# A change to a kernel

A Trainium2 kernel in Tile. Each change is traced through the code before it is run; then its result is given, and at the end why.

## The inputs

From the reference program:

~~~python
D_MODEL = 1024
BATCH = 1
SEQ = 256
DEPTH = 1
GRID_W = 64
CTX_LEN = 256
HG_DIM = 128
HG_WIDTH = D_MODEL // 2
HG_HEADS = HG_WIDTH // HG_DIM
MLP_WIDTH = D_MODEL - HG_WIDTH
MLP_HEADS = 4
MLP_DIM = MLP_WIDTH // MLP_HEADS
MLP_CHUNK = 128
SCAN_CHUNK = 32
MIX_WIDTH = HG_WIDTH + MLP_WIDTH
PROJ_WIDTH = 5 * HG_WIDTH + 2 * MLP_WIDTH
D_FF = 2816
CONV_W = 3
EPS = 1e-6
PLE_DIM = 256
BRANCH_WIDTH = D_MODEL // 2
N_BRANCH = 3
FOX_HEAD_DIM = 64
FOX_HEADS = BRANCH_WIDTH // FOX_HEAD_DIM
FOX_WIDTH = FOX_HEADS * FOX_HEAD_DIM
FOX_BLOCK = 128
SC_WIDTH = BRANCH_WIDTH
SC_KERNEL = 3
DN_HEAD_DIM = 128
DN_HEADS = BRANCH_WIDTH // DN_HEAD_DIM
DN_WIDTH = DN_HEADS * DN_HEAD_DIM
DN_CONV = 4
DN_CHUNK = 64
D_FF_2 = 128 * ((8 * D_MODEL // 3 + 127) // 128)
FFN_CONV = 3
IN_SIZES = (3 * FOX_WIDTH, FOX_HEADS, 3 * SC_WIDTH, 3 * DN_WIDTH, DN_HEADS, DN_HEADS, DN_WIDTH, N_BRANCH * D_MODEL)
IN_WIDTH = sum(IN_SIZES)
_drawn_inputs = setup_inputs
def setup_inputs(seed=0):
    out = dict(first_inputs(seed))
    for name, value in second_inputs(seed + 1).items():
        if name != "x":
            out[name + "_2"] = value
    return out
def setup_inputs(seed=0):
    import zlib
    import numpy as np
    out = dict(_drawn_inputs(seed))
    spreads = {}
    factors = {'ctx': 8.0,
     'c_ctx': 8.0,
     'hg_norm': 2.909,
     'sgu_norm_g': 2.85,
     'sgu_norm_b': 8.0,
     'b_spatial': 2.812,
     'conv_b': 8.0,
     'g_mix_2': 2.927,
     'fox_q_gain_2': 132.15,
     'fox_k_gain_2': 200.0,
     'dn_norm_gain_2': 34.179,
     'g_ffn_2': 14.934,
     'g_ple_2': 200.0,
     'w_ple_gate_2': 24.336,
     'p_2': 8.0,
     'b_fox_f_2': 6.396,
     'w_ple_2': 8.0}
    for name, (base, spread) in spreads.items():
        noise = np.random.default_rng([zlib.crc32(name.encode()), seed]).standard_normal(out[name].shape)
        drawn = base * np.exp(spread * noise) if base else spread * noise
        out[name] = __import__('jax').numpy.asarray(drawn.astype(out[name].dtype))
    for name, factor in factors.items():
        out[name] = (out[name] * factor).astype(out[name].dtype)
    return out
~~~

## The kernel

This version passes the check below. Parts that the changes do not touch are left out, as marked.

~~~python
from itertools import chain
import numpy as np
import concourse.bass as bass
from concourse import mybir
F32 = mybir.dt.float32
F32R = mybir.dt.float32r
I32 = mybir.dt.int32
AF = mybir.ActivationFunctionType
ALU = mybir.AluOpType
AX = mybir.AxisListType
PSUM = bass.MemoryType.PSUM
EPS = 1e-6
# ... lines 13 to 19 left out
VEC = {}
# ... lines 21 to 36 left out
    at = lambda name, n=128, i=0: t[:, CST[name] + i : CST[name] + i + n]
# ... lines 38 to 58 left out
def interleave(main, fill, ratio=1.0):
    owed = 0.0
    alive = True
    for _ in main:
        owed += ratio
        while alive and owed >= 1.0:
            owed -= 1.0
            alive = next(fill, StopIteration) is not StopIteration
    for _ in fill:
        pass
class Net:
# ... lines 70 to 74 left out
    def plan_weights(self):
# ... lines 76 to 81 left out
        for j, n in enumerate(self.ada_after):
# ... lines 83 to 86 left out
            for _ in range(n):
                i = next(ada)
# ... lines 89 to 119 left out
        self.raw, self.split = {}, {}
# ... lines 121 to 125 left out
    def _load(self):
        key, ap, _ = self.plan[self.loaded]
        n = ap.shape[1]
        t = self.place.pop(key)() if key in self.place else self.wraw.tile([128, n], F32, tag="raw", name="raw")
        self.nc.sync.dma_start(t[:], ap)
        self.raw[key] = t
# ... lines 132 to 134 left out
    def _split(self):
# ... lines 136 to 139 left out
        if sp:
# ... lines 141 to 147 left out
            for at in range(0, n, 1024):
                c = slice(at, min(n, at + 1024))
                more = self.extra is not None and key[0] in self.extra[0] and key[1] % 2
                whi, wlo = self.extra[1:] if more else (self.whi, self.wlo)
# ... lines 152 to 175 left out
        mm = self.nc.tensor.matmul
        mm(ps, wh, xh, start=start, stop=False)
        mm(ps, wl, xh, start=False, stop=False)
        mm(ps, wh, xl, start=False, stop=stop)
# ... lines 180 to 188 left out
    def product(self, ps, parts, b0, K, xh, xl, tok=slice(0, 256)):
# ... lines 190 to 192 left out
    def panel(self, key, xh, xl, look=1):
        parts = self.weights(key, look)
        ps = self.pm.tile([128, 2, 256], F32, tag="mm", name="ps")
# ... lines 196 to 203 left out
    def two_wide(self, keys, xh, xl, n, mid):
        parts = [self.weights(key, 2 - i) for i, key in enumerate(keys)]
        ps = [[self.pm.tile([128, n], F32, tag="mm", name="psw") for _ in range(2)] for _ in keys]
# ... lines 207 to 218 left out
    def two_panels(self, keys, xh, xl, mid=None):
        parts = [self.weights(key, 2 - i) for i, key in enumerate(keys)]
        ps = [self.pm.tile([128, 2, 256], F32, tag="mm", name="ps") for _ in keys]
# ... lines 222 to 234 left out
    def panels(self, name, n, xh, xl):
        first = self.two_panels([(name, 0), (name, 1)], xh, xl)
        for j in range(n):
            yield j, first[j] if j < 2 else self.panel((name, j), xh, xl)
    def tokens(self, parts, xh, xl, b):
        ps = self.pm.tile([128, 256], F32, tag="mm", name="psv")
# ... lines 241 to 261 left out
    def token_sums(self, acc):
        st = self.pc.tile([128, 2], F32, tag="ch", name="st")
# ... lines 264 to 268 left out
    def rstd(self, acc, n):
        r = self.small.tile([128, 2], F32, tag="rstd", name="r")
        self.rsqrt(r[:], self.token_sums(acc)[:], n)
        return r
    def factor(self, acc, func=None):
        r = self.rstd(acc, 1024)
        if func is not None:
            self.table(func, r[:, 0:1])
        return self.keep(self.spread(r))
    def keep(self, ps):
        t = self.small.tile([128, 256], F32, tag="bcs", name="bcs", bufs=1)
        self.nc.scalar.copy(t[:], ps[:])
        return t
    def spread(self, cols):
        nc = self.nc
        dg = self.small.tile([128, 256], F32, tag="diag", name="dg", bufs=1)
        for b in range(2):
            nc.vector.tensor_scalar(dg[:, b * 128 : b * 128 + 128], self.eye, cols[:, b : b + 1], None, ALU.mult)
        ps = self.pc.tile([128, 256], F32, tag="ch", name="bc")
        nc.tensor.matmul(ps[:], self.ones, dg[:], start=True, stop=True)
        return ps
    def square_add(self, acc, x, first, gain=1.0, pool=None):
        nc = self.nc
        if first:
# ... lines 293 to 297 left out
    def hilo(self, hi, lo, x, by=None):
        self.nc.scalar.copy(hi, x)
        (by or self.nc.vector).tensor_tensor(lo, x, hi.bitcast(F32), ALU.subtract)
    def norm_split(self, x, bc, gain, hh, hl, shift=None, ks=range(8)):
        nc = self.nc
        for k in ks:
            h = self.small.tile([128, 256], F32, tag="h", name="h")
            nc.vector.scalar_tensor_tensor(h[:], x[:, k], gain[:, k : k + 1], bc[:], ALU.mult, ALU.mult)
            if shift is None:
                self.hilo(hh[:, k], hl[:, k], h[:])
            else:
                sh = shift[:, k : k + 1]
                nc.scalar.activation(hh[:, k], h[:], AF.Identity, bias=sh)
                nc.vector.scalar_tensor_tensor(hl[:, k], h[:], sh, hh[:, k].bitcast(F32), ALU.add, ALU.subtract)
    def build(self):
        tc, nc, A = self.tc, self.nc, self.A
        from contextlib import ExitStack
        with ExitStack() as es:
# ... lines 316 to 320 left out
            self.hp = pool("h", 1)
            self.extra = None
            self.pm, self.pc = pool("pm", 4, space=PSUM), pool("pc", 4, space=PSUM)
            self.plan_weights()
            x = self.res.tile([128, 8, 256], F32, tag="x", name="x")
            nc.sync.dma_start(x[:].rearrange("p k t -> p (k t)"), A["xT"])
            vec = self.cpool.tile([128, NV], F32, name="vec")
            first = VEC["norm_ffn"]
            nc.sync.dma_start(vec[:, 0:first], A["vec"][:, 0:first])
            self.V = lambda name, n, at=0: vec[:, VEC[name] + at : VEC[name] + at + n]
            cst = self.cpool.tile([128, NC], F32, name="cst")
            nc.sync.dma_start(cst[:, 0:272], A["cst"][:, 0:272])
            self.also["in1", 3] = [(vec[:, first:NV], A["vec"][:, first:NV]), (cst[:, 272:NC], A["cst"][:, 272:NC])]
            C = lambda name, n=128: cst[:, CST[name] : CST[name] + n]
            self.eye, self.ones, self.low, self.triu = C("eye"), C("ones"), C("low"), C("triu")
            self.ones_low = C("ones", 256)
            self.lev = lambda n: C("lev6") if n == 6 else cst[:, CST["lev"] + 64 * n : CST["lev"] + 64 * n + 64]
            self.eye_c = cst[:, CST["lev"] + 384 : CST["lev"] + 448]
            self.ind = cst[:, CST["ind"] : CST["ind"] + 64]
            self.fold = cst[:, CST["fold"] : CST["fold"] + 16]
            self.eps = self.cpool.tile([128, 1], F32, name="eps")
            nc.vector.memset(self.eps[:], EPS)
            self.rows = self.cpool.tile([128, NR], F32, name="rows")
            self.also["in1", 6] = [(self.rows[:], A["rows"])]
            self.mod = self.cpool.tile([128, 48], F32, name="mod")
            x1 = self.mixer1(x)
            x2 = self.ffn1(x1)
            x3 = self.mixer2(x2)
            with tc.tile_pool(name="ple", bufs=1) as P, tc.tile_pool(name="plew", bufs=2) as W2:
                p = P.tile([128, 2, 256], F32, name="p")
                nc.scalar.dma_start(p[:].rearrange("p k t -> p (k t)"), A["pT"])
                ph = P.tile([128, 2, 256], F32R, name="ph")
                pl = P.tile([128, 2, 256], F32R, name="pl")
                self.hilo(ph[:], pl[:], p[:])
                x4 = self.ffn2(x3)
                self.ple(x4, P, W2, ph, pl)
    def mixer1(self, x):
        tc, nc, A, V = self.tc, self.nc, self.A, self.V
        ctxp = tc.tile_pool(name="mix1", bufs=1)
        P = ctxp.__enter__()
        work = tc.tile_pool(name="mix1w", bufs=2)
        W2 = work.__enter__()
        ctx = []
        def ctx_tile():
            ctx.append(P.tile([128, 8, 256], F32, tag="ctx", name="ctx"))
            return ctx[0][:].rearrange("p k t -> p (k t)")
        self.also["in1", 2] = [(ctx_tile, A["ctxT"])]
        sgu = P.tile([128, 1024], F32, name="sgu")
        wsp = P.tile([128, 4, 128], F32, name="wsp")
        bsp = P.tile([1, 512], F32, name="bsp")
        bs = P.tile([33, 512], F32R, name="bs")
        nc.gpsimd.memset(bs[:].bitcast(F32), 0.0)
        one = P.tile([33, 128], F32R, name="one")
        nc.gpsimd.memset(one[:].bitcast(F32), 1.0)
        self.also["in1", 5] = [(sgu[:], A["sgu"]), (wsp[:].rearrange("p h q -> p (h q)"), A["w_sp"]), (bsp[:], A["b_sp"])]
        self.home["in1", 1] = [[(P, "gv"), (P, "ug")], [(P, "S"), (P, "f1")]]
        for k, tag in enumerate(("K", "Kc", "vt", "ctx")):
            self.place["ada", k] = lambda tag=tag: P.tile([128, 2048], F32, tag=tag, name="ada0")
        cs = P.tile([128, 8, 32], F32, name="cs")
        nc.vector.memset(cs[:], 0.0)
        self.table(AF.Silu, self.eps[:])
        def squares(t):
            acc = [self.small.tile([128, 256], F32, tag="acc", name="acc") for _ in range(2)]
            for k in range(8):
                self.square_add(acc[k % 2][:], t[:, k], k < 2, 1.0, W2)
            return acc
        def ada0(t):
            w = self.weights(("ada", t), t < 7) if t else w0
            ps = self.pc.tile([128, 256], F32, tag="ch", name="psa")
            for k in range(8):
                j = 32 * (k % 4)
                nc.tensor.matmul(ps[j : j + 32], cs[:, k], w[:, 256 * k : 256 * k + 256], start=k < 4, stop=k >= 4, tile_position=(0, j))
            r = W2.tile([128, 256], F32, tag="w", name="adar", bufs=5)
            nc.scalar.copy(r[:], ps[:])
            yield
            pt = self.pc.tile([128, 2, 2], F32, tag="ch", name="pta")
            for m in range(2):
                nc.tensor.matmul(pt[:, m], r[:, 128 * m : 128 * m + 128], self.fold[:, 0:2], start=True, stop=True)
            nc.vector.tensor_tensor(view(modc[:, 0, t : t + 1], [[16, 2], [8, 2]]), view(pt[:, 0, 0:1], [[1, 2], [2, 2]]),
                                    view(V("b_ada", 1, t), [[0, 2], [8, 2]]), ALU.add)
# ... lines 401 to 407 stand in the diff
                    nc.tensor.matmul(ps[32 * j : 32 * j + 32], cs[:, k], w[:, 512 * j : 512 * j + 512],
                                     start=k == 0, stop=k == 7, tile_position=(0, 32 * j))
                if k < 7:
                    yield
            r = W2.tile([128, 512], F32, tag="w", name="adar", bufs=5)
            nc.scalar.copy(r[:], ps[:])
            pt = self.pc.tile([128, 4, 4], F32, tag="ch", name="pta")
            for m in range(4):
                nc.tensor.matmul(pt[:, m], r[:, 128 * m : 128 * m + 128], view(self.eye, [[32, 4]]), start=True, stop=True)
            nc.vector.tensor_tensor(self.mod[:, 16 * g : 16 * g + 16].rearrange("p (j m) -> p m j", j=4), pt[:],
                                    V("b_ada", 16, 16 * g).rearrange("p (j m) -> p m j", j=4), ALU.add)
            yield
        modc = P.tile([128, 2, 16], F32, name="modc")
        A1 = P.tile([128, 2, 8], F32, name="A1")
        hh, hl = self.pair(0)
        hc, lc = self.pair(1)
        def gates(j):
            g, d = divmod(j - 2, 2)
            f = fs[g]
            parts = self.weights(("in1", j))
            tiles = [self.pm.tile([128, 512], F32, tag="mm", name="psf") for _ in range(2)]
            for c, h, l in ((slice(0, 256), hh, hl), (slice(256, 512), hc, lc)):
                for m in range(2):
                    self.product(tiles[m][:, c], parts, 8 * m, 8, h, l)
                yield
            for m, ps in enumerate(tiles):
                at = (2 * g + m) * 256
                c = slice(at, at + 256)
                nc.scalar.activation(f[:, d, m * 256 : m * 256 + 256], ps[:, 0:256], AF.Sigmoid)
                nc.scalar.activation(K[:, d, c], ps[:, 0:256], AF.Sigmoid, scale=-1.0)
                fc = W2.tile([128, 256], F32, tag="fc", name="fc")
                nc.scalar.activation(fc[:], ps[:, 256:512], AF.Sigmoid)
                nc.scalar.activation(Kc[:, d, c], ps[:, 256:512], AF.Sigmoid, scale=-1.0)
                if d == 0:
                    rev = view(fc[:, 255:256], [[-1, 256]])
                    nc.vector.tensor_tensor_scan(rev, rev, rev, 1.0, ALU.mult, ALU.min)
                    nc.vector.tensor_tensor(Kc[:, d, at : at + 255], Kc[:, d, at : at + 255], fc[:, 1:256], ALU.mult)
                else:
                    nc.vector.tensor_tensor_scan(fc[:], fc[:], fc[:], 1.0, ALU.mult, ALU.min)
                    nc.vector.tensor_tensor(Kc[:, d, at + 1 : at + 256], Kc[:, d, at + 1 : at + 256], fc[:, 0:255], ALU.mult)
        def queries(g, ps):
            sg = W2.tile([128, 2, 256], F32, tag="w", name="sg", bufs=5)
            nc.scalar.activation(sg[:], ps[:], AF.Sigmoid)
            q = qt[:, g * 512 : g * 512 + 512]
            nc.vector.scalar_tensor_tensor(q, ps[:].rearrange("p a b -> p (a b)"), HD,
                                           sg[:].rearrange("p a b -> p (a b)"), ALU.mult, ALU.mult)
        def values(j, dst, blocks, func):
            parts = self.weights(("in1", j))
            half = (j % 2) * 256
            for b in range(blocks):
                ps = self.tokens(parts, hh, hl, b) if b < 2 else self.tokens(parts, hc, lc, b - 2)
                nc.scalar.activation(dst[:, b, half : half + 256], ps[:], func)
        def gla(g):
            at = g * 512
            f = fs[g]
            q = qt[:, at : at + 512]
            sg = S[:, 4 * g : 4 * g + 4]
            mul = lambda o, a, b: nc.vector.tensor_tensor(o, a, b, ALU.mult)
            ksum = W2.tile([128, 512], F32, tag="w", name="ksum", bufs=5)
            nc.vector.tensor_tensor(ksum[:], K[:, 0, at : at + 512], K[:, 1, at : at + 512], ALU.add)
            ps = self.pc.tile([128, 4, 128], F32, tag="ch", name="pss")
            for i in range(4):
                c = slice(i * 128, i * 128 + 128)
                nc.tensor.matmul(ps[:, i], ksum[:, c], q[:, c], start=True, stop=True)
            mul(sg, ps[:], view(self.eye, [[0, 4], [1, 128]]))
            mul(Q[:, 0, at : at + 512], q, f[:, 1])
            mul(Q[:, 1, at : at + 512], q, f[:, 0])
            yield
            tot = [f[:, 0], f[:, 1]]
            for n in range(8):
                B = 1 << n
                nb = 512 // (2 * B)
                kx = W2.tile([128, 512], F32, tag="w", name="kx", bufs=5)
                nc.scalar.copy(view(kx[:, 0:1], [[2 * B, nb], [B, 2], [1, B]]),
                               view(K[:, 0, at : at + 1], [[2 * B, nb], [1024 + B, 2], [1, B]]))
                ps = self.pc.tile([128, 4, 128], F32, tag="ch", name="pss")
                for i in range(4):
                    if n < 7:
                        qa = view(Q[:, 0, at + 128 * i : at + 128 * i + 1], [[2 * B, 64 // B], [1024 + B, 2], [1, B]])
                    elif i % 2 == 0:
# ... lines 488 to 515 left out
        def outputs(g):
            st = self.pc.tile([128, 2, 2], F32, tag="ch", name="ost")
            for h in (2 * g, 2 * g + 1):
                at = h * 256
                sc = W2.tile([128, 2, 256], F32, tag="w", name="sc", bufs=5)
                ps = self.pc.tile([128, 2, 256], F32, tag="ch", name="psc")
# ... lines 522 to 527 left out
                po = self.pc.tile([128, 256], F32, tag="ch", name="po")
# ... lines 529 to 541 left out
        def heads(g):
# ... lines 543 to 545 left out
            for i in range(2):
# ... lines 547 to 549 left out
                bc = self.spread(r[:, 2 * i : 2 * i + 2])
# ... lines 551 to 563 left out
        def spatial():
            self.hilo(bs[0:1], bs[32:33], bsp[:])
            for b in range(2):
# ... lines 567 to 582 left out
                ps = self.pc.tile([128, 4, 128], F32, tag="ch", name="psz")
# ... lines 584 to 591 left out
        def more(j):
            for _ in range(self.ada_after[j]):
                next(later)
        def fill():
            for j in (8, 9):
                values(j, gv, 2, AF.Gelu)
                more(j)
                yield
            for j in (10, 11):
                ugates(j)
                more(j)
                yield
            sp = spatial()
            for j in (12, 13):
                for _ in range(2):
                    next(sp, None)
                zgates(j)
                yield
        def fill0():
            for j in (4, 5):
                for _ in gates(j):
                    pass
                more(j)
                yield
            for j in (6, 7):
                values(j, vt, 4, AF.Copy)
                more(j)
                yield
        def main1():
            o = outputs(0)
            for i, _ in enumerate(gla(1)):
                if i % 4 == 1:
                    next(o, None)
                yield
            yield from o
            yield from outputs(1)
        EN = mybir.EngineType
        mods = [ada0(t) for t in range(8)]
        pq = [self.pm.tile([128, 2, 256], F32, tag="mm", name="ps") for _ in range(2)]
        def row_block(k, j):
            for m in range(2):
                wh, wl = self.block(parts[j], 8 * m + k)
                self.mm3(pq[j][:, m], wh, wl, hh[:, k], hl[:, k], k == 0 and m == 0, k == 7 and m == 1)
        with tc.manual_schedule(engines={EN.PE, EN.Activation, EN.DVE}):
            warm = W2.tile([128, 256], F32, tag="w", name="warm", bufs=5)
            nc.vector.memset(warm[:], 0.0)
            def busy(n):
                ps = self.pc.tile([128, 256], F32, tag="ch", name="psw")
                for _ in range(n):
                    nc.tensor.matmul(ps[:], warm[:, 0:128], warm[:], start=True, stop=True)
            busy(8)
            acc = squares(x)
            nc.scalar.activation(cs[:, :, 0], V("c", 8), AF.Silu)
            nc.scalar.activation(cs[:, :, 1], V("c_ctx", 8), AF.Silu)
            r = self.rstd(acc, 1024)
            self.put_off = []
            w0 = self.weights(("ada", 0), 3)
            (h0, l0), (h1, l1), (h2, l2), (h3, l3) = self.put_off
            self.put_off = None
            parts = [self.weights(("in1", j), 2 - j) for j in range(2)]
            h0()
            next(mods[0])
            bcx = self.keep(self.spread(r))
            l0()
            next(mods[0], None)
            busy(4)
            h1()
            self.norm_split(x, bcx, A1[:, 0], hh, hl, modc[:, 0, 0:8], [0])
            l1()
            row_block(0, 0)
            next(mods[1])
            h2()
            l2()
            h3()
            l3()
            row_block(0, 1)
        with tc.manual_schedule(engines={EN.PE}):
            steps = [[("m", 1), ("m", 2), ("m", 2), ("m", 3), ("x", 1)]]
            for n in range(4, 8):
                steps.append([("m", n - 1), ("m", n), ("x", n - 2)])
            steps.append([("m", 7), ("x", 6), ("x", 7)])
            for kind, k in chain(*steps):
                if kind == "m":
                    next(mods[k], None)
                else:
                    self.norm_split(x, bcx, A1[:, 0], hh, hl, modc[:, 0, 0:8], [k])
                    for j in range(2):
                        row_block(k, j)
        self.dump("modc", modc[:])
        fs = [P.tile([128, 2, 512], F32, tag=f"f{g}", name="f") for g in range(2)]
        K = P.tile([128, 2, 1024], F32, tag="K", name="K")
        Kc = P.tile([128, 2, 1024], F32, tag="Kc", name="Kc")
        Q = P.tile([128, 2, 1024], F32, tag="ctx", name="Q")
        qt = P.tile([128, 1024], F32, tag="qt", name="qt")
        vt = P.tile([128, 4, 512], F32, tag="vt", name="vt")
        gv = P.tile([128, 2, 512], F32, tag="gv", name="gv")
        ug = P.tile([128, 4, 256], F32, tag="ug", name="ug")
        S = P.tile([128, 8, 128], F32, tag="S", name="S")
        Sx, oT = [], []
        for g in range(2):
            so = P.tile([128, 8, 128], F32, tag=f"f{g}", name="so")
            Sx.append(so[:, 0:4])
            oT.append(so[:, 4:8].rearrange("p (h b) t -> p h (b t)", h=2))
# ... lines 695 to 709 stand in the diff
            heads(g)
        self.dump("mod", self.mod[:, 16:48])
        x1 = self.res.tile([128, 8, 256], F32, tag="x", name="x1")
        acc = self.small.tile([128, 256], F32, tag="acc", name="acc", bufs=2)
        A2 = self.small.tile([128, 8], F32, tag="A2", name="A2", bufs=1)
        nc.vector.scalar_tensor_tensor(A2[:], self.mod[:, 32:40], 1.0, V("norm_ffn", 8), ALU.add, ALU.mult)
        g = self.pair(0, 258)
        sh = view(self.mod[:, 24:25], [[1, 8], [0, 2]])
        nc.scalar.copy(g[0][:, :, 256:258], sh)
        nc.vector.tensor_tensor(g[1][:, :, 256:258], sh, g[0][:, :, 256:258].bitcast(F32), ALU.subtract)
        for j, ps in self.panels("out1", 4, mh, ml):
            for m in range(2):
                i = 2 * j + m
                nc.vector.scalar_tensor_tensor(x1[:, i], ps[:, m], self.mod[:, 16 + i : 17 + i], x[:, i], ALU.mult, ALU.add)
                self.square_add(acc[:], x1[:, i], i == 0)
                self.pre(g, i, x1[:, i], A2[:, i : i + 1])
            if j == 0:
                self.table(AF.Sqrt, x1[:, 0, 0:1])
        self.acc, self.g, self.A2 = acc, g, A2
        self.dump("x1", x1[:])
        work.__exit__(None, None, None)
        ctxp.__exit__(None, None, None)
        return x1
    def head_norm(self, o, s, hh, hl):
        nc = self.nc
        st = self.pc.tile([4, 256], F32, tag="ch", name="hst")
        for h in range(4):
            sq = self.small.tile([128, 256], F32, tag="sq", name="sq")
            nc.scalar.activation(sq[:], o[h], AF.Square)
            nc.tensor.matmul(st[:], self.ind[:, 15 - h : 19 - h], sq[:], start=h == 0, stop=h == 3)
        r = self.small.tile([4, 256], F32, tag="hrs", name="hrs", bufs=1)
        nc.scalar.activation(r[:], st[:], AF.Sqrt, bias=self.eps[0:4], scale=1.0 / 128)
        nc.vector.reciprocal(r[:], r[:])
        self.hilo(self.rr[0:4], self.rr[32:36], r[:])
        yield
        for h in range(4):
            nc.vector.tensor_tensor(o[h], o[h], s[:, h], ALU.mult)
        for h in range(4):
            bc = self.pc.tile([128, 256], F32, tag="ch", name="hbc")
            nc.tensor.matmul(bc[:], bcol(self.pick[:, h : h + 1], 128), self.rr[:], start=True, stop=True)
            t = self.small.tile([128, 256], F32, tag="h", name="h")
            nc.vector.tensor_tensor(t[:], o[h], bc[:], ALU.mult)
            self.hilo(hh[:, h], hl[:, h], t[:])
    def ffn1(self, x1):
        tc, nc, V = self.tc, self.nc, self.V
        x2 = self.res.tile([128, 8, 256], F32, tag="x", name="x2")
        with (tc.tile_pool(name="ffn1", bufs=1) as P, tc.tile_pool(name="ffn1w", bufs=2) as W2,
              tc.tile_pool(name="ffn1h", bufs=4) as xhi, tc.tile_pool(name="ffn1l", bufs=4) as xlo):
            self.extra = ("up1",), xhi, xlo
            ah = P.tile([128, 22, 256], F32R, name="ah")
            al = P.tile([128, 22, 256], F32R, name="al")
            def gated(j, a, g, ba=None):
                g = g.rearrange("p (r c) -> p r c", r=4)
                acc = W2.tile([128, 4, 64], F32, tag="cacc", name="cacc")
                w = lambda i: V("conv_w", 1, 9 * j + i)
                nc.scalar.activation(acc[:], g, AF.Identity, bias=V("conv_b", 1, j), scale=w(4))
                for dy in (-1, 0, 1):
                    for dx in (-1, 0, 1):
                        if dx == 0 and dy == 0:
                            continue
                        r0, r1 = max(0, -dy), min(4, 4 - dy)
                        c0, c1 = max(0, -dx), min(64, 64 - dx)
                        o = acc[:, r0:r1, c0:c1]
                        nc.vector.scalar_tensor_tensor(o, g[:, r0 + dy : r1 + dy, c0 + dx : c1 + dx],
                                                       w((dy + 1) * 3 + dx + 1), o, ALU.mult, ALU.add)
                nc.scalar.activation(acc[:], acc[:], AF.Gelu)
                t = W2.tile([128, 256], F32, tag="prod", name="prod")
                u = acc[:].rearrange("p r c -> p (r c)")
                if ba is None:
                    nc.vector.tensor_tensor(t[:], a, u, ALU.mult)
                else:
                    nc.vector.scalar_tensor_tensor(t[:], a, ba, u, ALU.add, ALU.mult)
                self.hilo(ah[:, j], al[:, j], t[:], nc.gpsimd)
            hh, hl = self.pair(1)
            bcs = []
            def norm():
                bcs.append(self.factor(self.acc, AF.Gelu))
                self.norm_split(x1, bcs[0], self.A2, hh, hl, self.mod[:, 24:32])
            ps = self.two_wide([("up1", 0), ("up1", 1)], *self.g, 258, norm)
            bc = bcs[0]
# ... lines 790 to 802 left out
            acc = [self.small.tile([128, 256], F32, tag="acc", name="acc", bufs=2) for _ in range(2)]
# ... lines 804 to 815 left out
    def between(self, x2):
        nc, V = self.nc, self.V
        r, r2, v1, v2, t = (self.small.tile([128, 2], F32, tag=t, name=t) for t in ("rstd", "rstd2", "rv", "rv2", "rt"))
# ... lines 819 to 823 left out
        both = self.keep(self.spread(r2))
        xb = self.res.tile([128, 8, 256], F32, tag="x", name="xb")
        def finish():
            t = self.small.tile([128, 2], F32, tag="rt", name="rt")
            self.rsqrt_of(r[:], v1, t)
            bc = self.spread(r)
# ... lines 830 to 833 left out
    def down(self, key, ah, al):
        parts = None
        for m in range(8):
            ps = self.pm.tile([128, 256], F32, tag="mm", name="psd")
# ... lines 838 to 844 left out
    def mixer2(self, x2):
# ... lines 846 to 853 left out
        first = next(qk_panels)
        x, both, finish = self.between(x2)
        hh, hl = self.pair(1)
        self.norm_split(x2, both, self.gain, hh, hl)
# ... lines 858 to 870 left out
        st = self.pc.tile([16, 256], F32, tag="ch", name="fst")
        for j, ps in chain([first], qk_panels):
# ... lines 873 to 880 left out
        ps = self.pm.tile([32, 256], F32, tag="mm", name="pss")
# ... lines 882 to 886 left out
        pt = self.pm.tile([128, 2, 16], F32, tag="mm", name="pst")
# ... lines 888 to 921 left out
        pf = self.pc.tile([8, 256], F32, tag="ch", name="pf")
# ... lines 923 to 937 left out
        for i in range(8):
            b = self.pc.tile([128, 256], F32, tag="ch", name="fbc")
# ... lines 940 to 954 left out
        dst_ = self.pc.tile([8, 256], F32, tag="ch", name="dst")
# ... lines 956 to 973 left out
        for i in range(8):
            b = self.pc.tile([128, 256], F32, tag="ch", name="dbc")
# ... lines 976 to 981 left out
        def fox():
# ... lines 983 to 985 left out
            def scores(h):
# ... lines 987 to 991 left out
                ps = self.pc.tile([128, 384], F32, tag="ch", name="fps")
# ... lines 993 to 1009 left out
            def turn(h):
                pr = soft.pop(h)
                pT = self.pc.tile([128, 384], F32, tag="ch", name="pT")
# ... lines 1013 to 1017 left out
            def outs(h):
                pq = turned.pop(h)
                rw = slice(64 * (h % 2), 64 * (h % 2) + 64)
                if h % 2 == 0:
                    done["py"] = self.pc.tile([128, 256], F32, tag="ch", name="py")
# ... lines 1023 to 1046 left out
        mm = nc.tensor.matmul
        def delta_scores(h):
# ... lines 1049 to 1052 left out
            ps = self.pc.tile([128, 384], F32, tag="ch", name="dps")
# ... lines 1054 to 1061 left out
            pk = self.pc.tile([128, 384], F32, tag="ch", name="pk")
# ... lines 1063 to 1070 left out
            pq = self.pc.tile([128, 384], F32, tag="ch", name="pq")
# ... lines 1072 to 1074 left out
            pv = self.pc.tile([128, 2, 128], F32, tag="ch", name="pv")
# ... lines 1076 to 1078 left out
        def delta_inverse(g, Yf, XTc):
# ... lines 1080 to 1083 left out
            bank = lambda name: self.pc.tile([128, 4, 64], F32, tag="ch", name=name)
# ... lines 1085 to 1124 left out
        def delta_out(U, od):
            ps = lambda: self.pc.tile([128, 4, 128], F32, tag="ch", name="pu")
# ... lines 1127 to 1140 left out
            for h in range(4):
                po = self.pc.tile([128, 256], F32, tag="ch", name="dpo")
# ... lines 1143 to 1145 left out
        def delta():
# ... lines 1147 to 1154 left out
            while gs:
                for g in list(gs):
                    if next(g, StopIteration) is StopIteration:
# ... lines 1158 to 1169 left out
        def branch(t):
# ... lines 1171 to 1174 left out
            gates = []
            if t == 2:
                gates = done["gates"]
            for half in range(2):
                if t < 2:
                    gates = []
                    for j in range(2):
                        yield from gate(20 + 4 * t + 2 * half + j, gates)
                parts = self.weights(("br2", 2 * t + half))
                for pr in range(2):
                    ps = self.pm.tile([128, 2, 256], F32, tag="mm", name="psb")
# ... lines 1186 to 1188 left out
                    g = gates[pr if t < 2 else 2 * half + pr]
# ... lines 1190 to 1205 left out
        def fill():
# ... lines 1207 to 1233 left out
            done["gates"] = []
            for j in range(28, 32):
                yield from gate(j, done["gates"])
        def main():
            d, f = delta(), fox()
            while True:
                a = next(d, StopIteration)
                b = next(f, StopIteration)
# ... lines 1242 to 1246 left out
        for _ in branch(2):
            pass
# ... lines 1249 to 1253 left out
        for j, ps in self.panels("o2", 4, gh, gl):
# ... lines 1255 to 1266 left out
    def ffn2(self, x3):
        tc, nc, V = self.tc, self.nc, self.V
        x4 = self.res.tile([128, 8, 256], F32, tag="x", name="x4")
        with (tc.tile_pool(name="ffn2", bufs=1) as P, tc.tile_pool(name="ffn2w", bufs=2) as W2):
# ... lines 1271 to 1286 left out
            def norm():
                bcs.append(self.factor(self.acc, AF.Silu))
                self.norm_split(x3, bcs[0], V("g_ffn", 8), hh, hl)
# ... lines 1290 to 1309 left out
    def ple(self, x4, P, W2, ph, pl):
# ... lines 1311 to 1313 left out
        for j in range(4):
            ps = self.pm.tile([128, 2, 256], F32, tag="mm", name="psp")
# ... lines 1316 to 1319 left out
        for j, ps in self.panels("pg", 4, *self.g):
# ... lines 1321 to 1327 left out
def arrays_of(i):
# ... lines 1329 to 1366 left out
    at = [0]
# ... lines 1368 to 1370 left out
    gates = col(7).reshape(1024, 3, 1024)[:, [1, 0, 2]].reshape(1024, 3072)
    w_in2 = np.concatenate([col(0), col(3), col(2), col(6), gates], axis=1)
    w_in2s = np.concatenate([col(1), col(5), col(4)], axis=1)
    br = np.concatenate([panels(i["w_branch_2"][0, n], 512) for n in (1, 0, 2)])
    a = {
        "vec": np.concatenate([vec[k] for k in VEC], axis=1), "cst": constants(),
        "rows": np.concatenate([row(v) for v in rows], axis=1), "sgu": np.concatenate([row(v) for v in sgu], axis=1),
        "xT": act(i["x"][0]), "ctxT": act(i["ctx"][0]), "pT": act(i["p_2"][0, 0]),
# ... lines 1379 to 1398 left out
~~~

## The check

Each version is built for the chip and then run in the instruction-level simulator with its race detector on. The run must end, and the outputs must be finite and agree with the reference within bounds. A version can fail by a data race, a semaphore race, a deadlock, NaN or inf, wrong values, a read of memory that it has not written, or a refusal by the build. The simulator fills memory that was never written with NaN and refuses most reads of bytes that still belong to an earlier tile. Tile gives a tile its slot at its first write; tiles of one tag take their slots in the order in which the code first writes them, while other ready work may be reordered; a deadlock over slots is found when the kernel is built. The race detector takes semaphore waits and drains, with what follows from them, as order. Queue order serves between TensorE's matmuls and transposes, except in the row-tile case below; on another engine it does not order a compute instruction's write after an earlier compute instruction's read, whatever the distance. It also counts as data races, when nothing orders them, two engines on one PSUM bank and 32-partition quadrant, reads included; two matmuls from different row tiles of one tiling mode into one bank and quadrant; and two Pool instructions in which different Q7 cores both read or both write the same 16 partitions, the cores being counted from each operand's start partition. A wait on an engine's compute instruction covers its earlier compute instructions. Most reads of SBUF or PSUM bytes last written under another tensor's name are refused, padding included.

## Change 1, to the kernel above

~~~diff
--- before.py
+++ after.py
@@ -401,7 +401,7 @@
             a = view(A1[:, 0, t : t + 1], [[8, 2]])
             nc.vector.scalar_tensor_tensor(a, view(modc[:, 0, 8 + t : 9 + t], [[16, 2]]), 1.0, bcol(V("norm_mix", 1, t), 2), ALU.add, ALU.mult)
         def ada(g):
-            ps = self.pm.tile([128, 512], F32, tag="mm", name="psa")
+            ps = (self.pc if g == 1 else self.pm).tile([128, 512], F32, tag="ch" if g == 1 else "mm", name="psa")
             for k in range(8):
                 w = self.weights(("ada", 8 * g + k))
                 for j in range(4):
@@ -695,15 +695,18 @@
         sz = P.tile([128, 4, 256], F32, tag="qt", name="sz")
         for g in range(2):
             queries(g, pq[g])
-        self.norm_split(ctx[0], self.keep(self.spread(self.rstd(squares(ctx[0]), 1024))), A1[:, 1], hc, lc, modc[:, 1, 0:8])
         later = chain(ada(1), ada(2))
-        first = [gates(2), gates(3)]
-        for g in first:
-            next(g)
-        for j in (2, 3):
-            for _ in first[j - 2]:
-                pass
-            more(j)
+        with tc.manual_schedule(engines={EN.PE}):
+            first = [gates(2), gates(3)]
+            next(first[0])
+            r = self.rstd(squares(ctx[0]), 1024)
+            next(first[1])
+            self.norm_split(ctx[0], self.keep(self.spread(r)), A1[:, 1], hc, lc, modc[:, 1, 0:8])
+            for g in first:
+                next(later)
+                next(later)
+                for _ in g:
+                    pass
         interleave(gla(0), fill0(), 0.6)
         interleave(main1(), fill(), 0.4)
         for g in range(2):
~~~

### Trace

1. Hunks in order.
- Hunk 1: the accumulator `ps` of `ada(g)`, [128, 512] fp32, one 2 KiB bank, moves for g = 1 from pool `pm` tag "mm" to pool `pc` tag "ch". `ada(2)` stays in "mm". Both pools have 4 slots.
- Hunk 2a: the norm of `ctx[0]` is taken apart. `rstd` comes after the first stage of `gates(2)`; `spread`, `keep` and `norm_split` into `hc, lc` come after the first stage of `gates(3)`. The block sits under `tc.manual_schedule(engines={EN.PE})`.
- Hunk 2b: `more(2)`, `more(3)` give way to two `next(later)` each, placed before the rest of each `gates` generator.

2. Are `hc, lc` written before they are read? In `gates`, the loop `for c, h, l in ((slice(0, 256), hh, hl), (slice(256, 512), hc, lc))` yields after each half. `next(first[0])` and `next(first[1])` each run only the `hh, hl` half. The `hc, lc` half runs in `for _ in g`, after `norm_split`. The old code ran `norm_split` before both; the new order still puts the writes ahead of the first read.

3. Is `ctx[0]` ready, and does tag "ctx" free in order? `ctx_tile` is loaded through `self.also["in1", 2]`, and the old code read `ctx[0]` before `gates(2)` called `weights(("in1", 2))`. The new read comes later in code order than the old one, so the load is already traced. `Q` shares tag "ctx" and is first written in `gla(0)`, after `norm_split` has made the last read. No new overlap arises.

4. Count of `next(later)`. `ada(g)` yields 7 times in the k loop and once at the end: 8 per g, 16 in the chain. `more(j)` calls `next(later)` with no default, so an overrun would raise at build. The new code takes 4 steps where the old took `ada_after[2] + ada_after[3]`. The values of `self.ada_after` are set in lines left out. If the sum was 4, the total is unchanged, and the weight plan keeps the same keys with each ada pair asked for after both `in1` 2 and 3, as in the old code, where `first` had already fetched both. The verdict does not rest on this line.

5. Slots of "mm" in the new block. `pq[0], pq[1]` hold two slots until `queries` reads them on ScalarE and VectorE. `gates(2)` writes tiles T20, T21 into the two free slots. `gates(3)` writes T30, T31 once `pq` is released, which depends only on `queries`, traced earlier. All four slots are then held until the sigmoids at the end of each generator. Had `ada(1)` taken "mm" at the first `next(later)`, it would be a fifth tile written ahead of the matmuls that finish T20 and T21, a cycle. Hunk 1 moves it to "ch" and removes that cycle. `ada(2)` starts only after 8 steps, and 4 are taken here, so it asks for nothing in this block.

6. PE order under the manual schedule: T20/T21 first halves, `token_sums` (tile `st`), T30/T31 first halves, the `spread` matmul (`bc`), ada k = 0, 1, T20/T21 second halves, ada k = 2, 3, T30/T31 second halves. `st` needs `squares(ctx[0])`, `bc` needs `r` and `dg`, the second halves need `norm_split`. Each depends only on work earlier in this list or on ScalarE and VectorE work that waits on nothing later. The T30 writes need `pq` freed by `queries`, which precedes everything here. No backward edge is found.

7. Slots of "ch" while `psa` of `ada(1)` is live. It is first written at k = 0 and released after `nc.scalar.copy(r[:], ps[:])` at step 8 of `later`. Before it, `st` is released by `rsqrt` and `bc` by `keep`. After it, `interleave(gla(0), fill0(), 0.6)` runs. Trip 1 of `gla(0)` writes a "pss" tile, read at once by `mul(sg, ps[:], ...)`. With owed 0.6, 1.2, the first fill step runs after trip 2: `gates(4)` in "mm", then `more(4)`. Each level n = 0..7 takes one more "pss". One slot is pinned, three rotate. At the end of `ada(1)`, `pt` takes a "ch" slot while `psa` is being released; `pt` needs `r`, which needs only the last ada matmul. Does a "pss" tile wait on `psa`? Slots come from a free pool at first write, so a "pss" takes any of the three others. The rest of the level body, lines 488 to 515, is left out; the printed part shows one "ch" tile per level, well under three.

8. Accumulation in the moved bank. `nc.tensor.matmul(ps[32 * j : 32 * j + 32], ..., start=k == 0, stop=k == 7, tile_position=(0, 32 * j))` opens four groups, one per quadrant. The Trainium skill, PSUM — Partial Sum Buffer, states that a first matmul clears the written-bits only in its own bank and the quadrants it writes, so the four groups are independent. `psa` holds a whole bank alone, so no "pss", `st` or `bc` matmul with `start=True` lands in it between k = 0 and k = 7. All four writes have row position 0, so no second row tile enters the bank. All 128 partitions and 512 columns are written at k = 0, before the copy reads them.

9. Gate groups split over time. T20 columns 0:256 are complete before columns 256:512 start. A `start` on the second half clears bits but leaves data, and the first half gets no later accumulation. The interleaved ada matmuls go to another bank. No engine reads T20 until both halves are traced, and Tile draws the wait from those writes.

10. Space and small tags. A [128, 512] fp32 tile is 2048 bytes, the bank size to which "ch" slots are padded already ([128, 4, 128] "pss" is the same size). PSUM stays at 8 banks. Tag "bcs" has one slot: the new `keep` needs `bcx` released, and its last reader, `norm_split(x, ...)` for k = 7, lies in the earlier block. `r` under "rstd" is held across one `gates` stage that takes no such tile.

11. Raw weight slots. The ada loads for keys 8 to 11 are consumed on PE before the second halves of `gates(2)` and `gates(3)`, while the split parts of `in1` 2 and 3 are still held. Ada weights are read from the raw tile, whose slot frees after four matmuls that read only `cs` and that tile. The pool sizes and look-ahead are in lines left out.

12. Weighing. No fault follows from the printed lines. The riskiest new access is the long-held `psa` in tag "ch" beside four full "mm" slots; the line `(self.pc if g == 1 else self.pm).tile(...)` closes the "mm" cycle, and three "ch" slots remain for `gla(0)`. The residual risks are a slot deadlock in unseen weight or `gla` code and the count in step 4. The version is expected to pass.

Verdict before the run: it passes the check (chance of passing: 77 in 100).

### Result

The version passed the check.

## Why change 1 passed

A near version deadlocked:

~~~text
DeadlockException: Deadlock detected!
Tile raw_299 (needed by I-300, InstDMACopy from kernel.py::130) is waiting for a slot of tag 'raw' (without tag= or offset=, a tile's tag is its name) of pool 'wraw' (bufs=3); all of that tag's slots are held by raw_206, raw_250, raw_281.
Tile psa_708 (needed by I-709, InstMatmult from kernel.py::408) is waiting for a slot of tag 'mm' of pool 'pm' (bufs=4); all of that tag's slots are held by psf_533, psf_534, psf_619, psf_620.
If the tiles on a line above must be live at the same time, raise bufs= for their tag or give some of them another tag.
  line 1398, in kernel: with _tile.TileContext(nc) as tc:
~~~

From that version to this one:

~~~diff
--- before.py
+++ after.py
@@ -402,5 +402,5 @@
             nc.vector.scalar_tensor_tensor(a, view(modc[:, 0, 8 + t : 9 + t], [[16, 2]]), 1.0, bcol(V("norm_mix", 1, t), 2), ALU.add, ALU.mult)
         def ada(g):
-            ps = self.pm.tile([128, 512], F32, tag="mm", name="psa")
+            ps = (self.pc if g == 1 else self.pm).tile([128, 512], F32, tag="ch" if g == 1 else "mm", name="psa")
             for k in range(8):
                 w = self.weights(("ada", 8 * g + k))
~~~

The weak place is tag "mm" of pool `pm`, built as `pool("pm", 4, space=PSUM)`. After `next(first[0])` and `next(first[1])`, each `gates` call holds two "psf" tiles, so 2 + 2 = 4 slots are taken. They are released only by the `AF.Sigmoid` reads, which need the `hc, lc` matmuls. The new loop traces `next(later)` ahead of those matmuls under `tc.manual_schedule(engines={EN.PE})`, so the first matmul of `ada(1)` needs a bank at that point.

The line `(self.pc if g == 1 else self.pm).tile(...)` gives it a slot of "ch", where `st` and `bc` have readers that wait on nothing later.

The near version lacks that line. Its message shows `psa_708`, needed by I-709, waiting for "mm" while `psf_533`, `psf_534`, `psf_619` and `psf_620` hold all four slots. The wait of `raw_299` is likely a consequence: raw tiles whose TensorE readers stand at or behind the blocked matmul are not released. The rule comes from the code and the message: a first write cannot precede, in a fixed PE order, the matmuls that free its slot. The deadlock was found at build, so no program resulted.

The original kernel kept `psa` in "mm" safely, since `more(j)` followed the whole of `gates(2)`. The changed version on a chip: not run.

The trace in hindsight. Step 5 decided it: four "psf" tiles fill "mm" and a fifth would close a cycle, which the near version's message confirms. Step 11 is false as worded in placing keys 8 to 11 before the second halves of both `gates(2)` and `gates(3)`: keys 10 and 11 come after those of `gates(2)`, as step 6 lists.

Steps 4, 7 and 11 rested on left-out lines, step 3 on unprinted `self.also` handling. The pass settles that `later` is not overrun, that three "ch" slots serve `gla(0)`, and that the raw slots suffice; the message gives `wraw` as bufs=3.

To carry over. When a change moves an accumulator's first matmul ahead of the matmuls that finish other PSUM tiles under a manual PE order, count the live tiles of that tag at that matmul against the tag's bufs. If the tag is full, check that the tile comes from a tag whose holders are released by earlier work.
